# A change to a kernel

A Trainium2 kernel in Tile for eight cores. Each change is traced through the code before it is run; then its result is given, and at the end why.

## The inputs

From the reference program:

~~~python
D_MODEL = 2048
BATCH = 1
SEQ = 256
DEPTH = 1
HEAD_DIM = 128
DIFF_HEADS = D_MODEL // 512
DIFF_V_DIM = 2 * HEAD_DIM
FOX_HEADS = D_MODEL // 256
Q_BLOCK = 128
ROPE_THETA = 10000.0
N_GROUPS = 4
EXPERTS_PER_GROUP = 8
N_EXPERTS = N_GROUPS * EXPERTS_PER_GROUP
TOP_K = 2
EXPERT_FF = D_MODEL // 4
MOE_BLOCK = 128
LN_EPS = 1e-5
DEEPNORM_ALPHA = (2 * DEPTH) ** 0.25
DEEPNORM_BETA = (8 * DEPTH) ** -0.25
DIFF_QK_COLS = DIFF_HEADS * 2 * HEAD_DIM
DIFF_V_COLS = DIFF_HEADS * DIFF_V_DIM
FOX_QK_COLS = FOX_HEADS * HEAD_DIM
FOX_V_COLS = FOX_HEADS * HEAD_DIM
GATE_COLS = 2 * D_MODEL
IN_SIZES = (DIFF_QK_COLS, DIFF_QK_COLS, DIFF_V_COLS, FOX_QK_COLS, FOX_QK_COLS, FOX_V_COLS, FOX_HEADS, GATE_COLS)
IN_COLS = sum(IN_SIZES)
IN_SPLITS = tuple(np.cumsum(IN_SIZES)[:-1].tolist())
VALUE_SEGMENTS = (2, 5)
kernel_name = "hybrid_diffattn_fox_hmoe_deepnorm"
~~~

The reference program's inputs, by name, type and shape, before any split over the cores:

~~~text
x: bfloat16 [1, 256, 2048]
w_in: bfloat16 [1, 2048, 10248]
b_forget: bfloat16 [1, 8]
lam_q1: bfloat16 [1, 128]
lam_k1: bfloat16 [1, 128]
lam_q2: bfloat16 [1, 128]
lam_k2: bfloat16 [1, 128]
diff_norm_g: bfloat16 [1, 4, 256]
w_proj_diff: bfloat16 [1, 1024, 2048]
w_proj_fox: bfloat16 [1, 1024, 2048]
w_out: bfloat16 [1, 2048, 2048]
ln1_g: bfloat16 [1, 2048]
ln1_b: bfloat16 [1, 2048]
w_router_group: bfloat16 [1, 2048, 4]
b_router_group: bfloat16 [1, 4]
w_router_expert: bfloat16 [1, 4, 2048, 8]
b_router_expert: bfloat16 [1, 4, 8]
w_gate: bfloat16 [1, 32, 2048, 512]
w_up: bfloat16 [1, 32, 2048, 512]
w_down: bfloat16 [1, 32, 512, 2048]
ln2_g: bfloat16 [1, 2048]
ln2_b: bfloat16 [1, 2048]
~~~

## The kernel

This version passes the check below.

~~~python
import math
import numpy as np
import ml_dtypes
from concourse import mybir, bass
BF = mybir.dt.bfloat16
F32 = mybir.dt.float32
FP = mybir.dt.float16
U32 = mybir.dt.uint32
I32 = mybir.dt.int32
AX = ("core_a", "core_b", "hbm")
AF = mybir.ActivationFunctionType
OP = mybir.AluOpType
XL = mybir.AxisListType
ALL = [list(range(8))]
ALPHA = 2.0 ** 0.25
LAM_INIT = 0.8 - 0.6 * math.exp(0.0)
EPS = 1e-5
SCALE = 128 ** -0.5
CAP = 64
LIM = 64
def input_shard_spec():
    return {
        "w_gate": (None, AX, None, None),
        "w_up": (None, AX, None, None),
        "w_down": (None, AX, None, None),
        "w_proj_diff": (None, None, AX),
        "w_proj_fox": (None, None, AX),
        "w_out": (None, AX, None),
    }
def _tables():
    bf = ml_dtypes.bfloat16
    inv = 10000.0 ** (-np.arange(0, 128, 2, dtype=np.float32) / 128.0)
    ang = np.arange(256, dtype=np.float32)[:, None] * inv[None, :]
    cos = np.concatenate([np.cos(ang), np.cos(ang)], 1).T
    sin = np.concatenate([np.sin(ang), np.sin(ang)], 1).T
    rope = np.zeros((2, 128, 2, 256), np.float32)
    rope[0, :, 0], rope[0, :, 1] = cos, sin
    rope[1, :, 0], rope[1, :, 1] = 1.0, 0.0
    i = np.arange(128)
    ident = np.eye(128, dtype=np.float32)
    strict = (i[:, None] < i[None, :]).astype(np.float32)
    e16 = np.zeros((128, 16), np.float32)
    e16[i, i % 16] = 1.0
    blk = np.stack([i < 64, i >= 64], 1) * 0.25
    s16 = np.zeros((128, 4, 128), np.float32)
    for k in range(4):
        for r in range(128):
            s16[k * 4 + (r // 16) % 4, k, r] = 1.0
    iota = np.broadcast_to(np.arange(1, 65, dtype=np.float32)[None], (128, 64))
    iota8 = np.broadcast_to(np.arange(8, dtype=np.float32)[None], (128, 8))
    ch = np.concatenate([ident, strict, e16, blk, iota, iota8], 1).astype(np.float16)
    s16 = s16[0:16].reshape(16, 512).astype(bf)
    return rope.astype(np.float16), ch, s16
def kernel(tc, ins, outs):
    nc = tc.nc
    V, S, G, PE, SP = nc.vector, nc.scalar, nc.gpsimd, nc.tensor, nc.sync
    rope_np, ch_np, s16_np = _tables()
    rope_d = nc.inline_tensor(rope_np, name="rope_tab")
    ch_d = nc.inline_tensor(ch_np, name="ch_tab")
    s16_d = nc.inline_tensor(s16_np, name="s16_tab")
    md_np = np.zeros((2, 128, 4), np.float32)
    md_np[0, :, 0] = 1.0
    md_np[1, :, 1] = 1.0
    md_d = nc.inline_tensor(md_np, name="md_tab")
    from contextlib import ExitStack
    es2 = ExitStack()
    with ExitStack() as es:
        es.enter_context(tc.manual_schedule(engines={
            mybir.EngineType.PE, mybir.EngineType.DVE, mybir.EngineType.Activation, mybir.EngineType.SP, mybir.EngineType.Pool}))
        cst = es.enter_context(tc.sbuf_pool(name="cst", bufs=1))
        wp = es.enter_context(tc.sbuf_pool(name="wp", bufs=1))
        big = es.enter_context(tc.sbuf_pool(name="big", bufs=1))
        ps = es.enter_context(tc.psum_pool(name="ps", bufs=8))
        NW = 16
        S_preload = nc.scalar.preload_act_table_set
        DEPTH = 4
        issued = []
        smalls = []
        def spdma(out, in_, throttle=True):
            d = SP.dma_start(out=out, in_=in_)
            if throttle:
                if len(issued) >= DEPTH:
                    tc.add_manual_dep(d.ins, issued[-DEPTH].ins.name,
                                      mybir.DependencyInfo(mybir.DependencyClass.Sync, mybir.DependencyReason.DATA),
                                      reason="bounded prefetch queue")
                issued.append(d)
                if smalls:
                    o, i_ = smalls.pop(0)
                    SP.dma_start(out=o, in_=i_)
            return d
        def W(shape, name, dt=BF):
            return wp.tile(shape, dt, name=name, tag="w", bufs=NW)
        def C(shape, dt, name):
            return cst.tile(shape, dt, name=name)
        def T(shape, dt, name):
            return cst.tile(shape, dt, name=name, tag="t2k", bufs=8)
        def P(shape, dt=F32, name="pb"):
            t = ps.tile([128, 512], F32, name=name, tag="b", bufs=8)
            ap = t[:] if dt == F32 else t[:].bitcast(dt)
            return ap
        x = ins["x"][0]
        w_in = ins["w_in"][0].rearrange("(j p) c -> p j c", p=128)
        nc.scalar.preload_act_table_set("natural_log_exp_and_others")
        ch = C([128, 346], FP, "ch")
        S.dma_start(out=ch[:], in_=ch_d[:])
        identh, strict = ch[:, 0:128], ch[:, 128:256]
        e16, blk = ch[:, 256:272], ch[:, 272:274]
        identb = C([128, 128], BF, "identb")
        V.tensor_copy(identb[:], identh)
        ident = identb[:]
        x_sb = W([128, 2, 2048], "x_sb")
        for hh in range(2):
            for b in range(2):
                spdma(x_sb[:, b, hh * 1024:(hh + 1) * 1024], x[b * 128:(b + 1) * 128, hh * 1024:(hh + 1) * 1024])
        pid = SP.partition_id()
        pida = S.partition_id()
        wf = C([128, 16, 2], BF, "wf")
        S.dma_start(out=wf[:], in_=w_in[:, :, bass.ds((pida % 4) * 2 + 6144, 2)])
        rope = big.tile([128, 2, 256], FP, name="rope", tag="C", bufs=1)
        S.dma_start(out=rope[:], in_=rope_d[bass.ds(pida // 4, 1)].rearrange("o p a t -> p (o a) t"))
        s16t = C([16, 512], BF, "s16t")
        S.dma_start(out=s16t[:], in_=s16_d[:])
        s16 = s16t[:].rearrange("p (k r) -> p k r", k=4)
        def Cap(shape, dt, name):
            return C(shape, dt, name)[:]
        rotm, selz = Cap([128, 128], FP, "rotm"), Cap([128, 240], FP, "selz")
        blkf = Cap([128, 2], F32, "blkf")
        mask, ones_b, ones_h = Cap([128, 128], BF, "mask"), Cap([128, 128], BF, "ones_b"), Cap([128, 128], FP, "ones_h")
        tri2, same4, nsame4 = Cap([128, 256], F32, "tri2"), Cap([128, 128], F32, "same4"), Cap([128, 128], F32, "nsame4")
        ident_f, epsc = Cap([128, 128], F32, "ident_f"), Cap([128, 4], F32, "epsc")
        iota_f = Cap([128, 72], F32, "iota_f")
        ones_f, iota1, iota8 = tri2[:, 128:256], iota_f[:, 0:64], iota_f[:, 64:72]
        def derive_tables():
            V.tensor_scalar(rotm[:, 0:64], identh[:, 64:128], -1.0, None, OP.mult)
            V.tensor_copy(rotm[:, 64:128], identh[:, 0:64])
            V.memset(ones_b, 1.0)
            V.memset(ones_h, 1.0)
            V.memset(tri2[:, 128:256], 1.0)
            V.memset(epsc, 0.0)
            V.memset(epsc[:, 1:2], EPS)
            V.tensor_scalar(mask, strict, -1e30, None, OP.mult)
            V.tensor_tensor(tri2[:, 0:128], strict, identh, OP.add)
            V.tensor_copy(blkf, blk)
            for k in range(2):
                V.tensor_scalar(same4[:, k * 64:(k + 1) * 64].rearrange("p (a c) -> p a c", a=4),
                                e16.unsqueeze(1).to_broadcast([128, 4, 16]), blkf[:, k:k + 1], None, OP.mult)
            V.tensor_scalar(nsame4, same4, -1.0, None, OP.mult)
            V.memset(selz, 0.0)
            V.tensor_copy(selz[:, 112:128], e16)
            V.tensor_copy(ident_f, identh)
            V.tensor_copy(iota_f, ch[:, 274:346])
        base = pid * 256 + (pid // 4) * 2048
        wsec = {}
        def wload(nm, off, bb):
            t = W([128, 16, 256], "w" + nm)
            for hh in range(4):
                spdma(t[:, hh * 4:(hh + 1) * 4, :], w_in[:, hh * 4:(hh + 1) * 4, bass.ds(bb + off, 256)])
            wsec[nm] = t
        md = C([128, 4], F32, "md")
        bfg = C([128, 2], BF, "bfg")
        lamv = T([1, 4, 128], BF, "lamv")
        dng = C([128, 2], BF, "dng")
        xown = C([128, 512], BF, "xown")
        lnp = C([16, 512], BF, "lnp")
        wrb = big.tile([64, 32 * 76], BF, name="wrb", tag="B", bufs=1)
        wrr = wrb[:, 0:128].rearrange("p (j g) -> p j g", g=4)
        wre = wrb[:, 128:1152].rearrange("p (g j e) -> p g j e", g=4, j=32)
        br = C([1, 40], BF, "br")
        V.memset(br[:, 4:8], -3e38)
        sm_ = smalls.append
        sm_((md[:], md_d[bass.ds(pid // 4, 1)].rearrange("o p a -> p (o a)")))
        sm_((bfg[:], ins["b_forget"][:, bass.ds((pid % 4) * 2, 2)].to_broadcast([128, 2])))
        for k, nm in enumerate(("lam_q1", "lam_k1", "lam_q2", "lam_k2")):
            sm_((lamv[:, k, :], ins[nm][:, :]))
        sm_((dng[:], ins["diff_norm_g"][0][bass.ds(pid % 4, 1)].rearrange("o (e p) -> p (o e)", p=128)))
        sm_((wrr, ins["w_router_group"][0].rearrange("(p j) g -> p j g", j=32)))
        for g in range(4):
            sm_((wre[:, g], ins["w_router_expert"][0, g].rearrange("(p j) e -> p j e", j=32)))
        for k, nm in enumerate(("ln1_g", "ln1_b", "ln2_g", "ln2_b")):
            sm_((lnp[k * 4:(k + 1) * 4, :], ins[nm].rearrange("o (q f) -> (o q) f", q=4)))
        for b in range(2):
            sm_((xown[b * 64:(b + 1) * 64, :], x[bass.ds(pid * 16 + b * 128, 16), :].rearrange("p (q f) -> q p f", q=4)))
        sm_((br[:, 0:4], ins["b_router_group"][:, :]))
        sm_((br[:, 8:40], ins["b_router_expert"][:, :, :].rearrange("o g e -> o (g e)")))
        gbase = pid * 256
        wload("k", 1024, base)
        wload("q", 0, base)
        wload("v", 2048, base)
        wload("g0", 6152, gbase)
        wload("g1", 8200, gbase)
        wg2 = [wsec["g0"], wsec["g1"]]
        wpj = W([128, 2, 8, 256], "wpj")
        for k, nm in enumerate(("w_proj_diff", "w_proj_fox")):
            for hh in range(2):
                spdma(wpj[:, k, hh * 4:hh * 4 + 4], ins[nm][0].rearrange("(j p) c -> p j c", p=128)[:, hh * 4:hh * 4 + 4, :])
        wout = W([128, 2, 2048], "wout")
        for hh in range(2):
            for k in range(2):
                spdma(wout[:, k, hh * 1024:(hh + 1) * 1024],
                      ins["w_out"][0, k * 128:(k + 1) * 128, hh * 1024:(hh + 1) * 1024])
        xT = W([128, 16, 256], "xT")
        for jj in range(4):
            tp = P(None, BF, "tp").rearrange("p (j t) -> p j t", j=4)
            for j4 in range(4):
                for b in range(2):
                    j = jj * 4 + j4
                    PE.transpose(tp[:, j4, b * 128:(b + 1) * 128], x_sb[:, b, j * 128:(j + 1) * 128], ident)
            (V.tensor_copy if jj % 2 == 0 else S.copy)(xT[:, jj * 4:(jj + 1) * 4, :], tp)
        derive_tables()
        qk = {}
        pqs = {}
        def proj_qk(nm):
            pq = P(None, F32, "pq").rearrange("p (h t) -> p h t", h=2)
            for h in range(2):
                for j in range(16):
                    PE.matmul(pq[:, h, :], wsec[nm][:, j, h * 128:(h + 1) * 128], xT[:, j, :],
                              start=j == 0, stop=j == 15)
            raw = T([128, 2, 256], FP, "raw" + nm)
            S.copy(raw[:], pq)
            t1 = T([128, 2, 256], F32, "t1" + nm)
            V.tensor_tensor(t1[:], pq, rope[:, 0:1, :].to_broadcast([128, 2, 256]), OP.mult)
            pqs[nm] = (raw, t1)
        def rope_qk(nm):
            raw, t1 = pqs[nm]
            pr = P(None, F32, "pr").rearrange("p (h t) -> p h t", h=2)
            PE.matmul(pr, rotm, raw[:], start=True, stop=True)
            t2 = T([128, 2, 256], F32, "t2" + nm)
            V.tensor_tensor(t2[:], pr, rope[:, 1:2, :].to_broadcast([128, 2, 256]), OP.mult)
            r = C([128, 2, 256], FP, "r" + nm)
            V.tensor_tensor(r[:], t1[:], t2[:], OP.add)
            qk[nm] = r
        proj_qk("k")
        pf = P(None, F32, "pf")
        for b in range(2):
            for j in range(16):
                PE.matmul(pf[:, b * 2:b * 2 + 2], xT[:, j, b * 128:(b + 1) * 128], wf[:, j, :],
                          start=j == 0, stop=j == 15)
        rope_qk("k")
        z = C([128, 4], F32, "zf")
        V.tensor_tensor(z[:].rearrange("p (b h) -> p b h", b=2), pf[:, 0:4].rearrange("p (b h) -> p b h", b=2),
                        bfg[:].unsqueeze(1).to_broadcast([128, 2, 2]), OP.add)
        za = C([128, 4], F32, "za")
        S.activation(za[:], z[:], AF.Abs)
        S.activation(za[:], za[:], AF.Exp, scale=-1.0)
        S.activation(za[:], za[:], AF.Ln, bias=1.0)
        nl = C([128, 4], F32, "nl")
        V.scalar_tensor_tensor(nl[:], z[:], 0.0, za[:], OP.min, OP.subtract)
        V.tensor_scalar(nl[:], nl[:], -1.0 / SCALE, md[:, 1:2], OP.mult, OP.mult)
        nlb = T([128, 4, 128], F32, "nlb")
        V.tensor_copy(nlb[:], nl[:].unsqueeze(2).to_broadcast([128, 4, 128]))
        proj_qk("q")
        lp = T([1, 2, 128], F32, "lp")
        ls = C([1, 8], F32, "ls")
        V.tensor_tensor(lp[:, 0, :], lamv[:, 0, :], lamv[:, 1, :], OP.mult)
        V.tensor_tensor(lp[:, 1, :], lamv[:, 2, :], lamv[:, 3, :], OP.mult)
        V.tensor_reduce(ls[:, 0:2], lp[:], XL.X, OP.add)
        S.activation(ls[:, 2:4], ls[:, 0:2], AF.Exp)
        V.tensor_tensor(ls[:, 4:5], ls[:, 3:4], ls[:, 2:3], OP.subtract)
        V.tensor_scalar(ls[:, 4:5], ls[:, 4:5], -LAM_INIT, None, OP.add)
        pv = P(None, F32, "pv").rearrange("p (b e) -> p b e", b=2)
        v_sb = C([128, 2, 256], FP, "v_sb")
        for b in range(2):
            for j in range(16):
                PE.matmul(pv[:, b, :], xT[:, j, b * 128:(b + 1) * 128], wsec["v"][:, j, :],
                          start=j == 0, stop=j == 15)
            if b == 0:
                rope_qk("q")
        plm = P(None, F32, "plm")
        PE.matmul(plm[:, 0:1], ones_f[0:1, :], ls[:, 4:5], start=True, stop=True)
        sc = C([128, 8], F32, "sc")
        V.tensor_copy(sc[:, 0:1], plm[:, 0:1])
        V.tensor_tensor(sc[:, 1:2], sc[:, 0:1], md[:, 0:1], OP.mult)
        V.tensor_tensor(sc[:, 2:3], sc[:, 1:2], md[:, 1:2], OP.add)
        gm = C([128, 2], F32, "gm")
        V.tensor_scalar(gm[:], dng[:], 1.0 - LAM_INIT, md[:, 0:1], OP.mult, OP.mult)
        V.tensor_scalar(gm[:], gm[:], md[:, 1:2], None, OP.add)
        mdh = C([128, 1], F32, "mdh")
        V.tensor_scalar(mdh[:], md[:, 0:1], -0.5, None, OP.mult)
        S.copy(v_sb[:], pv)
        pgs = {}
        def gate(k, c):
            if c == 0:
                pgs[k] = P(None, F32, "pg").rearrange("p (c t) -> p c t", c=2)
            for j in range(16):
                PE.matmul(pgs[k][:, c, :], wg2[k][:, j, c * 128:(c + 1) * 128], xT[:, j, :], start=j == 0, stop=j == 15)
        AT = [C([128, 2, 256], FP, f"AT{m}") for m in range(2)]
        sps = {}
        for i in range(2):
            n = 128 * (i + 1)
            for h in range(2):
                sp_ = P(None, F32, "sp")
                PE.matmul(sp_[:, 0:n], qk["q"][:, h, i * 128:(i + 1) * 128], qk["k"][:, h, 0:n], start=True, stop=False)
                PE.matmul(sp_[:, 0:n], nlb[:, h, :], tri2[:, 0:n], start=False, stop=False)
                if i == 1:
                    PE.matmul(sp_[:, 128:256], nlb[:, 2 + h, :], tri2[:, 0:128], start=False, stop=False)
                PE.matmul(sp_[:, n - 128:n], ident, mask, start=False, stop=True)
                sps[i, h] = sp_
        gate(0, 0)
        aa, prob, rs = {}, {}, {}
        mxs = {}
        for i in range(2):
            n = 128 * (i + 1)
            for h in range(2):
                sp_ = sps[i, h]
                mx = C([128, 2], F32, f"mx{i}{h}")
                mxs[i, h] = mx
                V.tensor_reduce(mx[:, 0:1], sp_[:, 0:n], XL.X, OP.max)
                V.tensor_scalar(mx[:, 0:1], mx[:, 0:1], -SCALE, None, OP.mult)
                pr_ = big.tile([128, n], F32, name=f"prob{i}{h}", tag="Y", bufs=4)
                S.activation(pr_[:], sp_[:, 0:n], AF.Exp, bias=mx[:, 0:1], scale=SCALE, accum_out=mx[:, 1:2])
                prob[i, h] = pr_
        for i in range(2):
            n = 128 * (i + 1)
            for h in range(2):
                ri = C([128, 1], F32, f"ri{i}{h}")
                V.reciprocal(ri[:], mxs[i, h][:, 1:2])
                rs[i, h] = ri
            cc_ = C([128, 3], F32, f"cc{i}")
            V.tensor_tensor(cc_[:, 0:1], rs[i, 1][:], sc[:, 1:2], OP.mult)
            V.tensor_tensor(cc_[:, 1:2], rs[i, 1][:], sc[:, 2:3], OP.mult)
            V.tensor_tensor(cc_[:, 2:3], rs[i, 0][:], md[:, 0:1], OP.mult)
            for m in range(2):
                tmp = T([128, n], F32, f"tmp{i}{m}")
                S.mul(tmp[:], prob[i, 1][:], cc_[:, m:m + 1])
                a = T([128, n], FP, f"a{i}{m}")
                V.scalar_tensor_tensor(a[:], prob[i, 0][:], rs[i, 0][:] if m == 0 else cc_[:, 2:3], tmp[:], OP.mult, OP.add)
                aa[i, m] = a
        gate(0, 1)
        for i in range(2):
            n = 128 * (i + 1)
            for m in range(2):
                tpa = P(None, FP, "tpa")
                for kt in range(i + 1):
                    PE.transpose(tpa[:, kt * 128:(kt + 1) * 128], aa[i, m][:, kt * 128:(kt + 1) * 128], identh)
                (S.copy if m == 0 else V.tensor_copy)(AT[m][:, 0:i + 1, i * 128:(i + 1) * 128],
                                                      tpa[:, 0:n].rearrange("p (k q) -> p k q", q=128))
        po = P(None, F32, "po").rearrange("p (e q) -> p e q", e=2)
        for m in range(2):
            PE.matmul(po[:, m, :], v_sb[:, 0, m * 128:(m + 1) * 128], AT[m][:, 0, :], start=True, stop=False)
            PE.matmul(po[:, m, 128:256], v_sb[:, 1, m * 128:(m + 1) * 128], AT[m][:, 1, 128:256], start=False, stop=True)
        sq = T([128, 2, 256], BF, "sq")
        S.activation(sq[:], po, AF.Square)
        wrc = wrb[:, 1152:2432].rearrange("p (j c) -> p j c", c=40)
        V.memset(wrc[:, :, 4:8], 0.0)
        V.tensor_copy(wrc[:, :, 0:4], wrr)
        V.tensor_copy(wrc[:, :, 8:40].rearrange("p j (g e) -> p j g e", g=4), wre.rearrange("p g j e -> p j g e"))
        pws = []
        for hh in range(2):
            pw = P(None, BF, "pw").rearrange("p (j r) -> p j r", j=16)
            for j in range(16):
                PE.transpose(pw[0:40, j, :], wrc[:, hh * 16 + j, :], ident[0:64, 0:64])
            pws.append(pw)
        pss = P(None, F32, "pss")
        for m in range(2):
            PE.matmul(pss[:, 0:256], ones_b, sq[:, m, :], start=m == 0, stop=m == 1)
        rr = T([128, 256], F32, "rr")
        epst = C([128, 1], F32, "epst")
        V.memset(epst[:], EPS)
        S.activation(rr[:], pss[:, 0:256], AF.Ln, bias=epst[:], scale=1.0 / 256)
        S.activation(rr[:], rr[:], AF.Exp, scale=mdh[:])
        gate(1, 0)
        gate(1, 1)
        oT = C([128, 2, 256], FP, "oT")
        for m in range(2):
            V.scalar_tensor_tensor(oT[:, m, :], po[:, m, :], gm[:, m:m + 1], rr[:], OP.mult, OP.mult)
        oA = big.tile([128, 8, 512], FP, name="oA", tag="A", bufs=1)
        rcv = big.tile([128, 2, 2048], FP, name="rcv", tag="C", bufs=1)
        cc1 = es2.enter_context(tc.collective(replica_groups=ALL, shared_outs=[oA[:], rcv[:]], sems=3))
        inc1 = cc1.remote_dma_broadcast_einops(oA[:], oT[:].rearrange("p e t -> p (e t)"), remote_sem=cc1.sems[0], repeat="R p f -> S p R f")
        cc1.wait_inc(cc1.sems[0], inc1, acquire=[oA[:]])
        wrT = W([40, 64, 32], "wrT")
        S_preload("silu_and_others")
        sg = [T([128, 2, 256], F32, f"sg{k}") for k in range(2)]
        S.activation(sg[0][:], pgs[0], AF.Tanh, scale=0.5)
        S.activation(sg[1][:], pgs[1], AF.Tanh, scale=0.5)
        S_preload("exp_and_others")
        for hh in range(2):
            V.tensor_copy(wrT[:, :, hh * 16:(hh + 1) * 16], pws[hh][0:40].rearrange("p j r -> p r j"))
        pw2 = P(None, BF, "pw2")[:, 0:640].rearrange("p (j c) -> p j c", j=16)
        wrTf = wrT[:].rearrange("c p j -> c (p j)")
        gb = C([128, 4, 512], BF, "gb")
        pgb = [P(None, F32, "pgb") for k in range(2)]
        for k in range(2):
            PE.matmul(pgb[k], s16[:, k, :], lnp[:], start=True, stop=True)
        for j in range(16):
            PE.transpose(pw2[:, j, :], wrTf[:, j * 128:(j + 1) * 128], ident[0:40, 0:40])
        for k in range(2):
            V.tensor_scalar(sg[k][:], sg[k][:], 0.5, 0.5, OP.mult, OP.add)
        S.copy(gb[:, 0, :], pgb[0])
        S.copy(gb[:, 1, :], pgb[1])
        wr = C([128, 16, 40], BF, "wr")
        V.tensor_copy(wr[:], pw2)
        pgb = [P(None, F32, "pgb") for k in range(2)]
        for k in range(2):
            PE.matmul(pgb[k], s16[:, 2 + k, :], lnp[:], start=True, stop=True)
            S.copy(gb[:, 2 + k, :], pgb[k])
        def pe_fill(n):
            pd = P(None, F32, "pd")
            for k in range(n):
                PE.matmul(pd, ident, xT[:, 0:2, :].rearrange("p a b -> p (a b)"), start=True, stop=True)
        mT = T([128, 2, 256], FP, "mT")
        pus = [P(None, F32, "pu").rearrange("p (c t) -> p c t", c=2) for k in range(2)]
        for c in range(2):
            for k in range(2):
                for j in range(8):
                    r, e = k * 4 + j // 2, j % 2
                    PE.matmul(pus[k][:, c, :], wpj[:, k, j, c * 128:(c + 1) * 128], oA[:, r, e * 256:(e + 1) * 256],
                              start=j == 0, stop=j == 7)
                V.tensor_tensor(sg[k][:, c], sg[k][:, c], pus[k][:, c], OP.mult)
            V.tensor_tensor(mT[:, c], sg[0][:, c], sg[1][:, c], OP.add)
        pin = big.tile([128, 2, 2048], FP, name="pin", tag="B", bufs=1)
        incs = []
        for b in range(2):
            pms = [P(None, F32, "pm") for n in range(4)]
            for k in range(2):
                for n in range(4):
                    PE.matmul(pms[n], mT[:, k, b * 128:(b + 1) * 128], wout[:, k, n * 512:(n + 1) * 512],
                              start=k == 0, stop=k == 1)
            for n in range(4):
                (V.tensor_copy if n % 2 == 0 else S.copy)(pin[:, b, n * 512:(n + 1) * 512], pms[n])
            incs.append(cc1.remote_dma_broadcast_einops(rcv[:, b], pin[:, b], remote_sem=cc1.sems[1 + b],
                                                        rearrange="R (S p) f -> S (R p) f"))
        xa = T([128, 512], F32, "xa")
        V.tensor_scalar(xa[:], xown[:], ALPHA, None, OP.mult)
        py1 = P(None, F32, "py1")
        PE.matmul(py1, ident_f, xa[:], start=True, stop=False)
        pe_fill(8)
        for b in range(2):
            cc1.wait_inc(cc1.sems[1 + b], incs[b], acquire=[rcv[:, b]])
        es2.close()
        nhalf = C([128, 1], F32, "nhalf")
        V.memset(nhalf[:], -0.5)
        def reduce_k(py, k, rows, stop):
            PE.matmul(py, selz[:, 112 - 16 * k:240 - 16 * k], rows, start=False, stop=stop)
        def stat_ps():
            pst = P(None, F32, "pst")
            PE.matmul(pst[:, 0:3], same4, epsc[:, 0:3], start=True, stop=False)
            return pst
        def layer_norm(pys, pst, kg, name, emit):
            st = C([128, len(pys), 6], F32, "st" + name)
            for k, (py, c0, c1) in enumerate(pys):
                V.bn_stats(st[:, k], py[:, 0:c1 - c0])
            mv = C([128, 2], F32, "mv" + name)
            V.bn_aggr(mv[:], st[:].rearrange("p k s -> p (k s)"))
            PE.matmul(pst[:, 2:3], nsame4, mv[:, 0:1], start=False, stop=False)
            V.scalar_tensor_tensor(mv[:, 1:2], mv[:, 0:1], mv[:, 0:1], mv[:, 1:2], OP.mult, OP.add)
            PE.matmul(pst[:, 0:2], same4, mv[:], start=False, stop=True)
            m2 = C([128, 4], F32, "m2" + name)
            V.tensor_copy(m2[:, 0:3], pst[:, 0:3])
            V.scalar_tensor_tensor(m2[:, 3:4], m2[:, 0:1], m2[:, 2:3], m2[:, 1:2], OP.mult, OP.add)
            rstd = C([128, 1], F32, "rstd" + name)
            G.tensor_tensor(rstd[:], m2[:, 3:4], nhalf[:], OP.pow)
            t = T([128, 512], F32, "lnt" + name)
            for py, c0, c1 in pys:
                V.scalar_tensor_tensor(t[:, c0:c1], py[:, 0:c1 - c0], m2[:, 0:1], gb[:, kg, c0:c1], OP.subtract, OP.mult)
            for py, c0, c1 in pys:
                emit(c0, c1, t[:, c0:c1], rstd)
            return t, rstd
        pst1 = stat_ps()
        for k in range(8):
            reduce_k(py1, k, rcv[:, k // 4, (k % 4) * 512:(k % 4 + 1) * 512], k == 7)
        hb = C([128, 512], FP, "hb")
        def h_out(c0, c1, t, rstd):
            V.scalar_tensor_tensor(hb[:, c0:c1], t, rstd[:], gb[:, 1, c0:c1], OP.mult, OP.add)
        t1_, rstd1 = layer_norm([(py1, 0, 512)], pst1, 0, "1", h_out)
        hA = big.tile([128, 4096], FP, name="hA", tag="A", bufs=1)
        wc = C([128, 2, 4], F32, "wc")
        cc2 = es2.enter_context(tc.collective(replica_groups=ALL, shared_outs=[hA[:], wc[:]], sems=2))
        inc3 = cc2.remote_dma_broadcast_einops(hA[:], hb[:], remote_sem=cc2.sems[0], repeat="R (k p) f -> S (R p) (k f)", sizes={"k": 8})
        ph = P(None, FP, "ph")
        for f in range(4):
            PE.transpose(ph[:, f * 128:(f + 1) * 128], hb[:, f * 128:(f + 1) * 128], identh)
        hTq = T([128, 4, 4, 32], FP, "hTq")
        phv = ph[:, 0:512].rearrange("p (f b q t) -> p f b q t", f=4, b=2, q=4)
        S.copy(hTq[:, :, :, 16:32], phv[:, :, 1])
        V.tensor_copy(hTq[:, :, :, 0:16], phv[:, :, 0])
        pl = P(None, F32, "pl")
        PE.matmul(pl[0:32, 0:40], ones_b[0:1, 0:32], br[:], start=True, stop=False)
        for f in range(4):
            for q in range(4):
                PE.matmul(pl[0:32, 0:40], hTq[:, f, q, :], wr[:, q * 4 + f, :], start=False, stop=q + f == 6)
        mg = C([32, 8], F32, "mg")
        V.max(mg[:], pl[0:32, 0:8])
        ig = C([32, 8], U32, "ig")
        V.max_index(ig[:], mg[:], pl[0:32, 0:8])
        igf = C([32, 2], F32, "igf")
        V.tensor_copy(igf[:, 0:1], ig[:, 0:1])
        V.tensor_scalar(igf[:, 1:2], mg[:, 0:1], -1.0, None, OP.mult)
        ge = C([32, 5], F32, "ge")
        S.activation(ge[:, 0:4], pl[0:32, 0:4], AF.Exp, bias=igf[:, 1:2], accum_out=ge[:, 4:5])
        oh = C([32, 4], F32, "oh")
        V.tensor_scalar(oh[:], iota8[0:32, 0:4], igf[:, 0:1], None, OP.is_equal)
        sm = T([32, 4, 8], F32, "sm")
        V.tensor_tensor(sm[:], pl[0:32, 8:40].rearrange("p (g e) -> p g e", g=4), oh[:].unsqueeze(2).to_broadcast([32, 4, 8]), OP.mult)
        sel = C([32, 8], F32, "sel")
        V.tensor_reduce(sel[:], sm[:].rearrange("p g e -> p e g"), XL.X, OP.add)
        m8 = C([32, 8], F32, "m8")
        V.max(m8[:], sel[:])
        w12 = C([32, 3], F32, "w12")
        V.tensor_tensor(w12[:, 2:3], m8[:, 1:2], m8[:, 0:1], OP.subtract)
        S.activation(w12[:, 1:2], w12[:, 2:3], AF.Exp)
        S_preload("silu_and_others")
        i8 = C([32, 8], U32, "i8")
        V.max_index(i8[:], m8[:], sel[:])
        i8f = C([32, 2], F32, "i8f")
        V.tensor_copy(i8f[:], i8[:, 0:2])
        V.tensor_scalar(w12[:, 0:1], w12[:, 1:2], 1.0, ge[:, 4:5], OP.add, OP.mult)
        V.reciprocal(w12[:, 0:1], w12[:, 0:1])
        r8 = C([32, 2, 8], F32, "r8")
        V.tensor_scalar(r8[:, 0, :], iota8[0:32, :], i8f[:, 0:1], w12[:, 0:1], OP.is_equal, OP.mult)
        V.tensor_tensor(w12[:, 1:2], w12[:, 1:2], w12[:, 0:1], OP.mult)
        V.tensor_scalar(r8[:, 1, :], iota8[0:32, :], i8f[:, 1:2], w12[:, 1:2], OP.is_equal, OP.mult)
        V.tensor_tensor(r8[:, 0, :], r8[:, 0, :], r8[:, 1, :], OP.add)
        wrt = C([32, 4, 8], F32, "wrt")
        V.tensor_tensor(wrt[:], r8[:, 0:1, :].to_broadcast([32, 4, 8]), oh[:].unsqueeze(2).to_broadcast([32, 4, 8]), OP.mult)
        hf = C([128, 512], F32, "hf")
        V.tensor_scalar(hf[:], t1_[:], rstd1[:], ALPHA, OP.mult, OP.mult)
        V.scalar_tensor_tensor(hf[:], gb[:, 1, :], ALPHA, hf[:], OP.mult, OP.add)
        py2 = [P(None, F32, f"py2{k}") for k in range(2)]
        for k in range(2):
            PE.matmul(py2[k][:, 0:256], ident_f, hf[:, k * 256:(k + 1) * 256], start=True, stop=False)
        pst2 = stat_ps()
        pe_fill(8)
        inc4 = cc2.remote_dma_broadcast_einops(wc[:], wrt[:].rearrange("p g e -> p (g e)"), remote_sem=cc2.sems[1],
                                               rearrange="R (b p) (S e) -> S (R p) b e", sizes={"b": 2})
        cc2.wait_inc(cc2.sems[0], inc3, acquire=[hA[:]])
        cc2.wait_inc(cc2.sems[1], inc4, acquire=[wc[:]])
        es2.close()
        mk = C([128, 2, 4], FP, "mk")
        V.tensor_scalar(mk[:], wc[:], 0.0, None, OP.is_gt)
        pp = P(None, F32, "pp")
        PE.matmul(pp[:, 0:8], strict, mk[:].rearrange("p b e -> p (b e)"), start=True, stop=False)
        PE.matmul(pp[:, 4:8], ones_h, mk[:, 0, :], start=False, stop=False)
        PE.matmul(pp[:, 8:12], ones_h, mk[:, 0, :], start=False, stop=False)
        PE.matmul(pp[:, 8:12], ones_h, mk[:, 1, :], start=False, stop=True)
        pos = C([128, 2, 4], F32, "pos")
        V.scalar_tensor_tensor(pos[:].rearrange("p b e -> p (b e)"), pp[:, 0:8], 1.0,
                               mk[:].rearrange("p b e -> p (b e)"), OP.add, OP.mult)
        sel0 = C([128, 2, 4, CAP], FP, "sel0")
        s0f = sel0[:].rearrange("p b e s -> p (b e) s")
        V.tensor_tensor(s0f, iota1.unsqueeze(1).to_broadcast([128, 8, CAP]),
                        pos[:].rearrange("p b e -> p (b e)").unsqueeze(2).to_broadcast([128, 8, CAP]), OP.is_equal)
        cnt = C([1, 1], F32, "cnt")
        V.tensor_reduce(cnt[:], pp[0:1, 8:12], XL.X, OP.max)
        cnt_i = C([1, 1], I32, "cnt_i")
        V.tensor_copy(cnt_i[:], cnt[:])
        wov = C([128, 2, 4], F32, "wov")
        V.scalar_tensor_tensor(wov[:], pos[:], float(LIM), wc[:], OP.is_gt, OP.mult)
        hv = hA[:].rearrange("p (b d) -> p b d", b=2)
        xg = big.tile([128, 16, 4 * CAP], FP, name="xg", tag="C", bufs=1)
        for j2 in range(8):
            px = P(None, F32, "px").rearrange("p (j s) -> p j s", j=2)
            for jj in range(2):
                j = j2 * 2 + jj
                for b in range(2):
                    PE.matmul(px[:, jj, :], hv[:, b, j * 128:(j + 1) * 128], sel0[:, b].rearrange("p e s -> p (e s)"),
                              start=b == 0, stop=b == 1)
            (V.tensor_copy if j2 % 2 == 0 else S.copy)(xg[:, j2 * 2:j2 * 2 + 2, :], px)
        selw = C([128, 2, 4, CAP], FP, "selw")
        V.tensor_tensor(selw[:].rearrange("p b e s -> p (b e) s"), s0f,
                        wc[:].rearrange("p b e -> p (b e)").unsqueeze(2).to_broadcast([128, 8, CAP]), OP.mult)
        ysb = [big.tile([128, 2, 512], FP, name=f"ysb{n}", tag="Y", bufs=4) for n in range(4)]
        sT = C([128, 2, 2, 128], FP, "sT")
        we, wd = {}, {}
        def load_gu(e):
            for nm in ("w_gate", "w_up"):
                src = ins[nm][0, e].rearrange("(j p) f -> p j f", p=128)
                for hh in range(2):
                    t = W([128, 8, 512], f"{nm}{e}{hh}")
                    for h2 in range(4):
                        spdma(t[:, h2 * 2:h2 * 2 + 2, :], src[:, hh * 8 + h2 * 2:hh * 8 + h2 * 2 + 2, :])
                    we[e, nm, hh] = t
        def load_d(e, hh):
            srcd = ins["w_down"][0, e].rearrange("(f p) d -> p f d", p=128)
            t = W([128, 2, 4, 512], f"wd{e}{hh}")
            for n in range(2):
                for h2 in range(2):
                    c0 = (hh * 2 + n) * 512
                    spdma(t[:, n, h2 * 2:h2 * 2 + 2, :], srcd[:, h2 * 2:h2 * 2 + 2, c0:c0 + 512])
            wd[e, hh] = t
        hTs = {}
        def gate_up(e):
            pgu = P(None, F32, "pgu").rearrange("p (g f s) -> p g f s", g=2, f=4)
            for gi, nm in enumerate(("w_gate", "w_up")):
                for j in range(16):
                    for f in range(4):
                        PE.matmul(pgu[:, gi, f, :], we[e, nm, j // 8][:, j % 8, f * 128:(f + 1) * 128],
                                  xg[:, j, e * CAP:(e + 1) * CAP],
                                  start=gi + j + f == 0, stop=(gi, j, f) == (1, 15, 3))
            sl = big.tile([128, 4, CAP], F32, name="sl", tag="sl", bufs=2)
            S.activation(sl[:], pgu[:, 0], AF.Silu)
            hT = big.tile([128, 4, CAP], BF, name="hT", tag="hT", bufs=2)
            V.tensor_tensor(hT[:], sl[:], pgu[:, 1], OP.mult)
            hTs[e] = hT
        def down_pair(e0, c0, c1, py):
            w = c1 - c0
            for f in range(4):
                for e in (e0, e0 + 1):
                    o0 = (e % 2) * 64
                    PE.matmul(py[o0:o0 + 64, 0:w], hTs[e][:, f, :], wd[e, c0 // 1024][:, (c0 // 512) % 2, f, c0 % 512:c0 % 512 + w],
                              start=f == 0, stop=f == 3)
        load_gu(0)
        load_gu(1)
        for hh in range(2):
            load_d(0, hh)
            load_d(1, hh)
        load_gu(2)
        load_gu(3)
        chunks = [(0, 512), (512, 1024), (1024, 1536), (1536, 1792), (1792, 2048)]
        for e in (2, 3):
            for hh in range(2):
                wd[e, hh] = W([128, 2, 4, 512], f"wd{e}{hh}")
        for c0, c1 in chunks:
            for e in (2, 3):
                srcd = ins["w_down"][0, e].rearrange("(f p) d -> p f d", p=128)
                st = wd[e, c0 // 1024][:, (c0 // 512) % 2]
                fs = 2 if c1 - c0 == 512 or (e, c1) == (3, 2048) else 4
                for f0 in range(0, 4, fs):
                    spdma(st[:, f0:f0 + fs, c0 % 512:c0 % 512 + c1 - c0], srcd[:, f0:f0 + fs, c0:c1])
        gate_up(0)
        pT = P(None, FP, "pT")
        for pr2 in range(2):
            for b in range(2):
                k = pr2 * 2 + b
                PE.transpose(pT[:, k * 128:(k + 1) * 128], selw[:, b, pr2 * 2:pr2 * 2 + 2, :].rearrange("p e s -> p (e s)"), identh)
        gate_up(1)
        V.tensor_copy(sT[:].rearrange("p a b t -> p (a b t)"), pT[:, 0:512])
        for n in range(4):
            py = P(None, F32, "pyd")
            down_pair(0, n * 512, n * 512 + 512, py)
            (V.tensor_copy if n % 2 == 0 else S.copy)(ysb[n][:, 0, :], py)
        gate_up(2)
        pin2_ = big.tile([128, 4, 2, 512], FP, name="pin2", tag="B", bufs=1)
        G.memset(pin2_[:], 0.0)
        pin2 = [pin2_[:, n] for n in range(4)]
        n_max = nc.values_load(cnt_i[0:1, 0:1], engines=[mybir.EngineType.PE, mybir.EngineType.DVE, mybir.EngineType.Activation, mybir.EngineType.SP],
                               min_val=0, max_val=256)
        with tc.If(n_max > LIM):
            hTa = W([128, 16, 256], "hTa", FP)
            wt = [W([128, 8, 512], f"ov{k}") for k in range(6)]
            pb = [P(None, F32, f"ovp{k}") for k in range(4)]
            pyo = P(None, F32, "pyo")
            ha = T([128, 4, 256], FP, "ha")
            sa = T([128, 2, 256], F32, "sa")
            for j4 in range(4):
                pt = pb[j4].bitcast(FP).rearrange("p (j t) -> p j t", j=4)
                for j in range(4):
                    for b in range(2):
                        PE.transpose(pt[:, j, b * 128:(b + 1) * 128], hv[:, b, (j4 * 4 + j) * 128:(j4 * 4 + j + 1) * 128], identh)
                V.tensor_copy(hTa[:, j4 * 4:(j4 + 1) * 4, :], pt)
            pv2 = [t.rearrange("p (f t) -> p f t", f=2) for t in pb]
            for e in range(4):
                for gi, nm in enumerate(("w_gate", "w_up")):
                    src = ins[nm][0, e].rearrange("(j p) f -> p j f", p=128)
                    for hh in range(2):
                        S.dma_start(out=wt[gi * 2 + hh][:], in_=src[:, hh * 8:(hh + 1) * 8, :])
                srcd = ins["w_down"][0, e].rearrange("(f p) d -> p f d", p=128)
                wdv = [wt[4 + hh][:].rearrange("p a b -> p (a b)").rearrange("p (f d) -> p f d", f=4) for hh in range(2)]
                for hh in range(2):
                    S.dma_start(out=wdv[hh], in_=srcd[:, :, hh * 1024:(hh + 1) * 1024])
                for gi in range(2):
                    for f in range(4):
                        for j in range(16):
                            PE.matmul(pv2[gi * 2 + f // 2][:, f % 2, :], wt[gi * 2 + j // 8][:, j % 8, f * 128:(f + 1) * 128],
                                      hTa[:, j, :], start=j == 0 and f % 2 == 0, stop=j == 15 and f % 2 == 1)
                for k in range(2):
                    S.activation(sa[:], pv2[k], AF.Silu)
                    V.tensor_tensor(ha[:, 2 * k:2 * k + 2, :], sa[:], pv2[2 + k], OP.mult)
                for b in range(2):
                    for n in range(4):
                        for f in range(4):
                            PE.matmul(pyo, ha[:, f, b * 128:(b + 1) * 128], wdv[n // 2][:, f, (n % 2) * 512:(n % 2 + 1) * 512],
                                      start=f == 0, stop=f == 3)
                        V.scalar_tensor_tensor(pin2[n][:, b, :], pyo, wov[:, b, e:e + 1], pin2[n][:, b, :], OP.mult, OP.add)
        gate_up(3)
        rcv2_ = W([128, 4, 2, 512], "rcv2", FP)
        rcv2 = [rcv2_[:, n] for n in range(4)]
        fin = big.tile([128, 2, 8, 256], BF, name="fin", tag="C", bufs=1)
        cc3 = es2.enter_context(tc.collective(replica_groups=ALL, shared_outs=[rcv2_[:], fin[:]], sems=len(chunks) + 4))
        incs, pms = [], {}
        def comb(c, k):
            c0, c1 = chunks[c]
            n, o, w = c0 // 512, c0 % 512, c1 - c0
            if k == 0:
                pms[c] = [P(None, F32, "pc") for b in range(2)]
                for b in range(2):
                    PE.matmul(pms[c][b][:, 0:w], identh, pin2[n][:, b, o:o + w], start=True, stop=False)
            for b in range(2):
                PE.matmul(pms[c][b][:, 0:w], sT[:, k, b, :], ysb[n][:, k, o:o + w], start=False, stop=k == 1)
        def arrive(c):
            c0, c1 = chunks[c]
            n, o, w = c0 // 512, c0 % 512, c1 - c0
            cc3.wait_inc(cc3.sems[c], incs[c], acquire=[rcv2[n][:, :, o:o + w]])
            for h in range(2):
                lo, hi = max(o, h * 256), min(o + w, (h + 1) * 256)
                for b in range(2):
                    if lo < hi:
                        reduce_k(py2[h][:, lo - h * 256:hi - h * 256], b * 4 + n, rcv2[n][:, b, lo:hi], (n, b) == (3, 1))
        comb(0, 0)
        for c, (c0, c1) in enumerate(chunks):
            n, o, w = c0 // 512, c0 % 512, c1 - c0
            py = P(None, F32, "pyd")
            down_pair(2, c0, c1, py)
            V.tensor_copy(ysb[n][:, 1, o:o + w // 2], py[:, 0:w // 2])
            S.copy(ysb[n][:, 1, o + w // 2:o + w], py[:, w // 2:w])
            if c + 1 < len(chunks):
                comb(c + 1, 0)
            comb(c, 1)
            for b in range(2):
                (V.tensor_copy if b == 0 else S.copy)(pin2[n][:, b, o:o + w], pms[c][b][:, 0:w])
            incs.append(cc3.remote_dma_broadcast_einops(rcv2[n][:, :, o:o + w], pin2[n][:, :, o:o + w],
                                                        remote_sem=cc3.sems[c], rearrange="R (S p) b f -> S (R p) b f"))
            if c > 0:
                arrive(c - 1)
        arrive(len(chunks) - 1)
        ob = T([128, 2, 256], BF, "ob")
        fsem = cc3.sems[len(chunks):]
        finc = []
        def o_out(c0, c1, t, rstd):
            h = c0 // 256
            V.scalar_tensor_tensor(ob[:, h], t, rstd[:], gb[:, 3, c0:c1], OP.mult, OP.add)
            for b in range(2):
                finc.append(cc3.remote_dma_broadcast_einops(
                    fin[:, h, b * 4:(b + 1) * 4].rearrange("p k f -> p (k f)"), ob[b * 64:(b + 1) * 64, h],
                    remote_sem=fsem[h * 2 + b], repeat="R (k p) f -> S (R p) (k f)", sizes={"k": 4}))
        layer_norm([(py2[0], 0, 256), (py2[1], 256, 512)], pst2, 2, "2", o_out)
        for h in range(2):
            for b in range(2):
                cc3.wait_inc(fsem[h * 2 + b], finc[h * 2 + b], acquire=[fin[:, h, b * 4:(b + 1) * 4]])
                (SP if b == 0 else S).dma_start(
                    out=outs[0][0, b * 128:(b + 1) * 128, :].rearrange("t (q h f) -> t q h f", q=4, h=2)[:, :, h, :],
                    in_=fin[:, h, b * 4:(b + 1) * 4, :])
        es2.close()
~~~

## The check

Each version is built for the chip and then run in the instruction-level simulator with its race detector on. The run must end, and the outputs must be finite and agree with the reference within bounds. A version can fail by a data race, a semaphore race, a deadlock, NaN or inf, wrong values, a read of memory that it has not written, or a refusal by the build. The simulator fills memory that was never written with NaN and refuses most reads of bytes that still belong to an earlier tile. Tile gives a tile its slot at its first write; tiles of one tag take their slots in the order in which the code first writes them, while other ready work may be reordered; a deadlock over slots is found when the kernel is built.

## Change 1, to the kernel above

~~~diff
--- before.py
+++ after.py
@@ -84,7 +84,7 @@
                                       mybir.DependencyInfo(mybir.DependencyClass.Sync, mybir.DependencyReason.DATA),
                                       reason="bounded prefetch queue")
                 issued.append(d)
-                if smalls:
+                if smalls and len(issued) % 3:
                     o, i_ = smalls.pop(0)
                     SP.dma_start(out=o, in_=i_)
             return d
@@ -198,6 +198,9 @@
             for k in range(2):
                 spdma(wout[:, k, hh * 1024:(hh + 1) * 1024],
                       ins["w_out"][0, k * 128:(k + 1) * 128, hh * 1024:(hh + 1) * 1024])
+        for o, i_ in smalls:
+            SP.dma_start(out=o, in_=i_)
+        smalls.clear()
         xT = W([128, 16, 256], "xT")
         for jj in range(4):
             tp = P(None, BF, "tp").rearrange("p (j t) -> p j t", j=4)
@@ -710,8 +713,9 @@
                 (V.tensor_copy if b == 0 else S.copy)(pin2[n][:, b, o:o + w], pms[c][b][:, 0:w])
             incs.append(cc3.remote_dma_broadcast_einops(rcv2[n][:, :, o:o + w], pin2[n][:, :, o:o + w],
                                                         remote_sem=cc3.sems[c], rearrange="R (S p) b f -> S (R p) b f"))
-            if c > 0:
-                arrive(c - 1)
+            if c > 1:
+                arrive(c - 2)
+        arrive(len(chunks) - 2)
         arrive(len(chunks) - 1)
         ob = T([128, 2, 256], BF, "ob")
         fsem = cc3.sems[len(chunks):]
~~~

### Trace

1. Hunks in the diff's order.
 - `if smalls and len(issued) % 3:` skips the side load on every third throttled SP load. It touches the order of small loads into `md`, `bfg`, `lamv`, `dng`, `wrb`, `lnp`, `xown` and `br`.
 - `for o, i_ in smalls: SP.dma_start(...)` and `smalls.clear()`, after the `wout` loads, issue whatever is left.
 - `if c > 1: arrive(c - 2)` delays the receives of chunks 0 to 2 by one more trip, and `arrive(len(chunks) - 2)` puts that of chunk 3 behind the loop. It touches `cc3.sems[0..4]`, `rcv2_` and the PSUM tiles `py2[0]`, `py2[1]`.

2. Are all small loads still issued? Queue length: `md` 1, `bfg` 1, `lamv` 4, `dng` 1, `wrr` 1, `wre` 4, `lnp` 4, `xown` 2, `br` 2, which is 20. The four `x_sb` loads run before the list is filled, so `issued` holds 4. Then k, q, v, g0, g1 give 20 loads, `wpj` 4 and `wout` 4: `len(issued)` runs from 5 to 32. The first (5) pops `md`; 6 skips; 7 pops `bfg`. Skips fall at 6, 9, 12, 15, 18, 21, 24, 27, 30, nine in all, so 28 - 9 = 19 pops. The one left is `br[:, 8:40]`, and the new loop issues it. `smalls.clear()` then stops later `spdma` calls, for the expert weights, from issuing it again. All 20 go out once.

3. Does any reader precede its writer in the code? `br` is first read as a whole by `PE.matmul(pl[0:32, 0:40], ones_b[0:1, 0:32], br[:], ...)`, far below the flush. Its columns 4:8 come from `V.memset(br[:, 4:8], -3e38)`, and 0:4 and 8:40 from the two loads, disjoint. `bfg`, `md`, `lamv`, `dng`, `lnp`, `xown` and `wrb` are read only after `xT` is built, and the flush stands before `xT`. Issue order on SP would not prove data landed (the Trainium skill's DMA page says completion is not FIFO), but each read is a tracked tile access, so it waits on that load's own completion. Closed.

4. Can the postponed first writes disturb slots? `lamv` has tag `t2k`, 8 slots. Its four loads are small numbers 3 to 6, popped while `issued` is 8, 10, 11 and 13, during the k, q and v loads. The next `t2k` writer is `rawk` in `proj_qk("k")`, later. `lamv` is still the first tile of its tag. `wrb` is the first tile of tag B; `pin` follows much later. The other small targets have their own slots. Tag order is unchanged.

5. Can SP block on the flush? The extra load carries no manual dependency, and the memset and the load before it on `br` touch other columns. The throttle waits on `issued[-DEPTH]`, which contains no small load, so the cycle "throttle waits on a small" cannot form. Its operands are the same DRAM-to-SBUF pair as before. Loop names `o` and `i_` are only rebound in `kernel`; `comb`, `arrive` and the chunk loop assign their own `o`.

6. The chunk loop, five trips. c=0: send 0. c=1: send 1. c=2: send 2, `arrive(0)`. c=3: send 3, `arrive(1)`. c=4: send 4, `arrive(2)`. After: `arrive(3)`, `arrive(4)`. Each chunk is received once, in ascending order, and `incs[c]` exists each time. Each wait has its own `cc3.sems[c]`, so a later send cannot meet an earlier wait. The `fsem` set begins at index 5, untouched.

7. Does the longer lag need more buffers? `rcv2[n][:, :, o:o + w]` and `pin2[n][:, :, o:o + w]` are distinct per chunk: c=3 holds columns 0:256 of n=3 and c=4 holds 256:512. Nothing rewrites either while a send is open. Three sends can be outstanding before the first wait instead of two; the Trainium skill gives no limit for that count, and the final output already issues four `finc` sends before its first wait.

8. PSUM slots: `py2` holds 2, `pst2` 1, and one `pyd` plus pairs `pc` for c and c+1 make 5, total 8. `arrive` allocates nothing and releases none of the ring's tiles, so delaying it cannot starve a slot. `pc` is freed by its copies into `pin2`, which precede the send and do not depend on any arrive for their data. No wait cycle follows, also across cores: a send needs no earlier receive in the loop.

9. Accumulation into `py2`. Both were opened with `start=True` over 256 columns in separate banks; the PSUM page says such a flag clears only its own bank and quadrants, so `pyd` and `pc` starts elsewhere do not disturb the sums. c=0..2 feed both halves, c=3 (n=3, o=0) closes `py2[0]`, c=4 closes `py2[1]` by `(n, b) == (3, 1)`. Those are the last matmuls there, as `arrive(3)` and `arrive(4)` come before `layer_norm`, which reads both. The sums keep their order.

10. Forecast: no fault was met. The riskiest new access is the late write of `br[:, 8:40]`, closed by the flush loop standing before the `pl` matmul; next is the received data of chunk 3, closed by `arrive(len(chunks) - 2)`. The version should pass.

Verdict before the run: it passes the check (chance of passing: 95 in 100).

### Result

The version passed the check.

## Why change 1 passed

A near version read memory that it had not written, or went out of bounds:

~~~text
concourse.bass_interp.WorkerFailure: Worker process crashed during simulation: 1 (exit code 1), 2 (exit code 1), 3 (exit code 1), 4 (exit code 1), 5 (exit code 1), 6 (exit code 1), 7 (exit code 1), 8 (exit code 1)
Worker 1 raised RuntimeError: Attempt to read data for sbuf tensor lnp_145 (id: 29) accessed memory that's partially uninitialized
(The other workers' errors are in this exception's `raised`, and on stderr.)
~~~

From that version to this one:

~~~diff
--- before.py
+++ after.py
@@ -85,5 +85,5 @@
                                       reason="bounded prefetch queue")
                 issued.append(d)
-                if smalls and len(issued) % 2 == 0:
+                if smalls and len(issued) % 3:
                     o, i_ = smalls.pop(0)
                     SP.dma_start(out=o, in_=i_)
@@ -199,4 +199,7 @@
                 spdma(wout[:, k, hh * 1024:(hh + 1) * 1024],
                       ins["w_out"][0, k * 128:(k + 1) * 128, hh * 1024:(hh + 1) * 1024])
+        for o, i_ in smalls:
+            SP.dma_start(out=o, in_=i_)
+        smalls.clear()
         xT = W([128, 16, 256], "xT")
         for jj in range(4):
~~~

The side loads could most easily have broken. `smalls` holds 20 entries. `len(issued)` runs from 5 to 32 while they are popped, and `if smalls and len(issued) % 3:` skips the nine multiples of 3, so 19 pops happen. The twentieth entry, `br[:, 8:40]`, is issued by `for o, i_ in smalls:`, ahead of every reader in code order; `smalls.clear()` keeps later `spdma` calls from repeating it.

The near version popped on `len(issued) % 2 == 0`: 14 pops, ending with the second of the four `lnp` loads, and no flush. The other two would come out only with the expert-weight loads, after `PE.matmul(pgb[k], s16[:, k, :], lnp[:], ...)`, which reads all 16 rows. Its message names `lnp_145` as partially uninitialized, which fits.

The rule comes from the code and the message: a write placed after a read in the program cannot order that read. Without the flush, `br[:, 8:40]` would likewise follow the `pl` matmul (not run).

The delayed `arrive` still declares every chunk once on its own `cc3.sems[c]`, and both last reductions precede `layer_norm`. `cc3.wait_inc` itself holds no engine; the later reads of the acquired `rcv2` slices wait.

The trace in hindsight. Step 2 decided it, with step 3 placing the readers. Recounted: 20 side loads, 28 throttled loads, nine skips, 19 pops, and `br[:, 8:40]` left for the flush. The pop positions 8, 10, 11 and 13 for `lamv` hold, as do the eight PSUM slots and the closing of `py2[0]` at c=3 and `py2[1]` at c=4. One clause of step 8 is too strong: no send needs an earlier receive for its data, but in code order the `reduce_k` matmuls of `arrive(c - 2)` stand on TensorE ahead of the next trip's matmuls, so send c follows the receive of chunk c - 3. Its conclusion stands, because every such link runs from a send to an earlier chunk and no cycle can close. The pass settles, for the simulator only, step 7's doubt about three sends before the first declared wait; no chip run shows it.

To carry over. When a change thins out a side queue drained by another loop, count the pops against the entries and check that the remainder is issued before the first reader in code order.
